# A change to a kernel

A Trainium2 kernel in raw Bass. Each change is traced through the code before it is run; then its result is given, and at the end why.

## The inputs

From the reference program:

~~~python
D_MODEL = 1024
BATCH = 1
SEQ = 512
DEPTH = 2
MEM_LEN = 256
EPS = 1e-6
N_EVEN = (DEPTH + 1) // 2
N_ODD = DEPTH // 2
HEAD_DIM = 64
SWA_Q_HEADS = (D_MODEL // 2) // HEAD_DIM
SWA_KV_HEADS = SWA_Q_HEADS // 4
WINDOW = 128
SWA_Q_COLS = SWA_Q_HEADS * HEAD_DIM
SWA_KV_COLS = SWA_KV_HEADS * HEAD_DIM
SWA_COLS = SWA_Q_COLS + 2 * SWA_KV_COLS
RWKV_HEADS = (D_MODEL // 2) // HEAD_DIM
RWKV_WIDTH = RWKV_HEADS * HEAD_DIM
RWKV_DECAY_RANK = 64
RWKV_A_RANK = 64
RWKV_GATE_RANK = 128
RWKV_COLS = 3 * RWKV_WIDTH + RWKV_DECAY_RANK + RWKV_A_RANK + RWKV_GATE_RANK
RWKV_LN_EPS = 64e-5
EVEN_IN_COLS = SWA_COLS + RWKV_COLS
EVEN_MIX_WIDTH = SWA_Q_COLS + RWKV_WIDTH
GLA_HEADS = 4
GLA_KEY_WIDTH = D_MODEL // 2
GLA_VAL_WIDTH = D_MODEL
GLA_DK = GLA_KEY_WIDTH // GLA_HEADS
GLA_DV = GLA_VAL_WIDTH // GLA_HEADS
GLA_GATE_RANK = 16
GLA_GATE_NORM = 16.0
GLA_CHUNK = 64
ODD_IN_COLS = 2 * GLA_KEY_WIDTH + 2 * GLA_VAL_WIDTH + GLA_GATE_RANK
XA_HEADS = 4
XA_HEAD_DIM = 128
~~~

The reference program's inputs, by name, type and shape:

~~~text
x: float32 [1, 512, 1024]
mem: float32 [1, 256, 1024]
norm_mix: float32 [2, 1024]
norm_xattn: float32 [2, 1024]
norm_moe: float32 [2, 1024]
norm_final: float32 [1024]
ev_w_in: float32 [1, 1024, 2560]
ev_sinks: float32 [1, 8]
ev_mu: float32 [1, 1792]
ev_w0: float32 [1, 512]
ev_w2: float32 [1, 64, 512]
ev_a0: float32 [1, 512]
ev_a2: float32 [1, 64, 512]
ev_g2: float32 [1, 128, 512]
ev_k_k: float32 [1, 512]
ev_k_a: float32 [1, 512]
ev_r_k: float32 [1, 8, 64]
ev_lnx_w: float32 [1, 512]
ev_lnx_b: float32 [1, 512]
ev_w_out: float32 [1, 1024, 1024]
od_w_in: float32 [1, 1024, 3088]
od_gate_up: float32 [1, 16, 512]
od_gate_b: float32 [1, 512]
od_onorm: float32 [1, 256]
od_w_out: float32 [1, 1024, 1024]
mem_norm: float32 [1024]
mem_wk: float32 [1024, 512]
mem_wv: float32 [1024, 512]
xa_wq: float32 [2, 1024, 512]
xa_wo: float32 [2, 512, 1024]
moe_w_group: float32 [2, 1024, 4]
moe_b_group: float32 [2, 4]
moe_w_expert: float32 [2, 1024, 32]
moe_b_expert: float32 [2, 32]
moe_w1: float32 [2, 32, 1024, 512]
moe_w3: float32 [2, 32, 1024, 512]
moe_w2: float32 [2, 32, 512, 1024]
~~~

## The kernel

This version passes the check below. Parts that the changes do not touch are left out, as marked.

~~~python
from contextlib import ExitStack
import concourse.bass as bass
from concourse import mybir
from concourse.alu_op_type import AluOpType as ALU
F32 = mybir.dt.float32
I32 = mybir.dt.int32
U32 = mybir.dt.uint32
ACT = mybir.ActivationFunctionType
AX = mybir.AxisListType
P = 128
SEQ, D, MEM = 512, 1024, 256
KD = D // P
TT = SEQ // P
MT = MEM // P
HD = 64
CH = 128
# ... lines 17 to 23 left out
NEG = -1e30
NG, NE, NX = 4, 8, 32
NR = NG + NX
# ... lines 27 to 33 stand in the diff
PARAMS = {}
NPAR = 0
for _name, _n in (("norm_mix", 16), ("norm_xattn", 16), ("norm_moe", 16), ("norm_final", 8), ("mem_norm", 8),
# ... lines 37 to 40 left out
LOADS = [("ev_kvx", 0), ("ev_q", 2), ("ev_k", 1), ("ev_r", 2), ("ev_v", 0), ("ev_o0", 1), ("ev_o1", 0),
# ... lines 42 to 46 left out
DONE = {"ev_kvx": ("proj_done", 8), "ev_q": ("proj_done", 6), "ev_k": ("proj_done", 12), "ev_r": ("post_v", 2),
        "ev_v": ("proj_done", 20), "ev_o0": ("res_done", 4), "ev_o1": ("res_done", 8),
        "xk": ("proj_done", 24), "xv": ("proj_done", 30), "xq0": ("proj_done", 28), "xo0": ("res_done", 16),
# ... lines 50 to 59 stand in the diff
SCORES = [(1, 0), (1, 1), (0, 0), (0, 1)]
TURN_BANK = (0, 2, 3, 0)
def use_of(name):
    slot, loaded, former = dict(LOADS)[name], 0, None
# ... lines 64 to 69 left out
class Steps:
    def __init__(self, eng, sem):
        self.eng, self.sem, self.n, self.base = eng, sem, 0, 0
    def did(self, ins):
        ins.then_inc(self.sem, 1)
        self.n += 1
    def settle(self):
        self.eng.wait_ge(self.sem, self.base + self.n)
    def then(self, ins):
        self.did(ins)
        self.settle()
    def enter(self, i, per):
        self.outer, self.per = self.base + self.n, per
        self.base, self.n = i * per + self.outer, 0
    def leave(self, trips):
        assert self.n == self.per, (self.n, self.per)
        self.base, self.n = 0, self.outer + trips * self.per
# ... lines 87 to 89 left out
def trunk(nc, a, hrows, out):
    with ExitStack() as ctx:
        KB = 1024
        cursor = [16512]
        def sb(name, shape, dt=F32, at=None):
            size = 4
            for n in shape[1:]:
                size *= n
            if at is None:
                at = cursor[0]
                cursor[0] += -(-size // 32) * 32
            return nc.alloc_sbuf_tensor_at(name, shape, dt, offset=at, align_bytes=4)
        XT = sb("XT", [P, KD, SEQ])
        HT_AT = cursor[0]
        HT = sb("HT", [P, KD, SEQ])
# ... lines 105 to 108 left out
        WORK = cursor[0]
        cursor[0] += 72 * KB
        ident = sb("ident", [P, P])
        ones = sb("ones", [P, P])
        pair = sb("pair", [P, P])
        tri = sb("tri", [P, 2, P])
# ... lines 115 to 118 left out
        bc = sb("bc", [P, 80])
        cst = sb("cst", [P, 2])
        small = sb("small", [P, 10, 8])
        assert cursor[0] <= nc.sbuf_usable_end, cursor[0]
        rs = sb("rs", [P, SEQ], at=WORK + 62 * KB)
        def col(name, k):
            c = PARAMS[name][0] + k
            return par[:, c:c + 1]
# ... lines 127 to 144 left out
        sp = sb("sp", [P, 8, 2 * P], at=S3 + 16 * KB)
# ... lines 146 to 208 left out
        xsq = sb("xsq", [P, KD, SEQ], at=WORK + 24 * KB)
# ... lines 210 to 212 left out
        xq = sb("xq", [P, 4, SEQ], at=WORK + 24 * KB)
# ... lines 214 to 268 stand in the diff
        hs = [sb(f"hs{b}", [P, FF], at=M3 + 12 * KB + 2 * KB * b) for b in range(2)]
        sl = [sb(f"sl{b}", [P, 4, BLK], at=M3 + 16 * KB + KB * b) for b in range(2)]
# ... lines 271 to 273 left out
        ps = ctx.enter_context(nc.psum_tensor("ps", [P, 8, 512], F32))
        s = {n: ctx.enter_context(nc.semaphore(n)) for n in (
# ... lines 276 to 281 left out
            "iv_tl", "iv_tr", "iv_u", "iv_ul", "iv_v", "iv_x", "akv_done", "akv_in", "wt_done", "wt_in", "u_done", "u_in",
# ... lines 283 to 289 stand in the diff
        w_loaded = [ctx.enter_context(nc.semaphore(f"w_loaded{i}")) for i in range(3)]
# ... lines 291 to 293 left out
        def _(sp):
# ... lines 295 to 330 left out
            def up_weights(L, b, e):
                up_half(L, b, e, 0)
                up_half(L, b, e, 1)
            def down_weights(L, b, e):
                sp.dma_start(W4[EXPERT[b] + 2], a["moe_w2"][L][e][0].rearrange("(p k) n -> p k n", p=P)).then_inc(w2_in[b], 16)
            def experts(L, pairs):
# ... lines 337 to 339 left out
                def up(b, i):
                    e = expert(b, i)
                    sp.wait_ge(s["hh_half"], i * 2 + (pairs * 2 + (b + L + 1)))
                    up_half(L, b, e, 0)
                    sp.wait_ge(s["hh_done"], i * 2 + (pairs * 2 + (b + L + 1)))
                    up_half(L, b, e, 1)
                def down(b, i):
# ... lines 347 to 358 stand in the diff
                up(1, 1)
# ... lines 360 to 388 left out
        def _(pool):
# ... lines 390 to 476 left out
            def add_squares(i, squares, width=SEQ):
                acc = squares[:, 0, :]
                for k in range(1, SQUARES_ADDED[i]):
                    pool.wait_ge(s["sq_ready"], KD * i + k + 1)
                    ins = g.tensor_tensor(acc, acc, squares[:, k, :], ALU.add)
                    if k + 1 < SQUARES_ADDED[i]:
                        st.then(ins)
                ins.then_inc(s["sq_added"], 1)
            def odd():
# ... lines 486 to 494 left out
                for c in range(NCH):
# ... lines 496 to 498 left out
                    g.tensor_tensor(yh, yh, grs[:, :, :].unsqueeze(2).broadcast_to([P, 4, 2, CH]), ALU.mult).then_inc(s["g_half"], 1)
                    pool.wait_ge(s["g_half"], c + 1)
# ... lines 501 to 545 stand in the diff
            sc = nc.scalar
            n = {"proj": 0, "norm": 0, "xt": 8}
            act.sem_inc(s["ck_y_in"], 1)
            act.sem_inc(s["y_in"], 1)
# ... lines 550 to 563 left out
            def norm(src, squares, width, early=False):
                for k in range(KD):
                    if early:
                        act.wait_ge(s["xt_ready"], n["xt"] - 7 + k)
                    sc.activation(squares[:, k, :], src[:, k, :], ACT.Square).then_inc(s["sq_ready"], 1)
                n["norm"] += 1
                act.wait_ge(s["sum_ready"], n["norm"])
                if n["norm"] > 1:
                    act.wait_ge(s["h_ready"], 8 * (n["norm"] - 1))
                inverse_root(rs[:, 0:width], ps[:, 7, 0:width], D, 0).then_inc(s["rstd_ready"], 1)
# ... lines 574 to 589 left out
            def even():
# ... lines 591 to 710 left out
                for q in range(4):
                    st.then(sc.activation(memT[:, 2 * q:2 * q + 2, :], ps[:, MEM_BANK[q], :].rearrange("p (k t) -> p k t", k=2), ACT.Copy))
                norm(memT, memN, MEM)
# ... lines 714 to 719 stand in the diff
                off = 4 * (L + 1)
                def exps(h):
                    act.wait_ge(s["sm_max"], off + h + 1)
                    for t in range(TT):
                        q = 4 * (h % 2) + t
                        ins = sc.activation(xp[:, h % 2, t, :], ps[:, 4 + 2 * (h % 2) + t // 2, MEM * (t % 2):MEM * (t % 2) + MEM], ACT.Exp,
                                            bias=snm[:, q:q + 1], scale=P ** -0.5, accum_out=sden[:, q:q + 1])
# ... lines 727 to 750 left out
            def odd():
# ... lines 752 to 773 left out
                with act.Fori(0, NCH) as c:
# ... lines 775 to 778 left out
                    sc.activation(gsq[:, :, :], y, ACT.Square).then_inc(s["g_sq"], 1)
                    sc.activation(HT[:, :, bass.ds(c * CH, CH)], y, ACT.Copy).then_inc(s["g_sq"], 1)
                    act.wait_ge(s["g_sum"], c + 1)
                    act.wait_ge(s["g_out"], c + 1)
# ... lines 783 to 801 stand in the diff
                    act.wait_ge(s["hh_done"], i * 2 + (pairs * 2 + (b + L + 3)))
                    sc.activation(hs[b][:, :].rearrange("p (k q) -> p k q", k=4), ps[:, 2 + b, :].rearrange("p (q k) -> p k q", k=4), ACT.Copy).then_inc(s["hs_in"], 1)
                def gate_hidden(b, i):
                    act.wait_ge(s["hs_turned"], i * 2 + (pairs * 2 + (b + 1)))
                    sc.activation(sl[b][:, :, :], ps[:, 4, :].rearrange("p (f c) -> p f c", f=4)[:, :, 0:BLK], ACT.Silu).then_inc(s["sl_in"], 1)
# ... lines 807 to 836 left out
        def _(pe):
            te = nc.tensor
            n = {"proj": 0, "norm": 0, "xt": 8, "added": 0}
            def mm(o, l, r, first=True, last=True):
                return te.matmul(o, l, r, start=first, stop=last)
# ... lines 842 to 849 left out
            def norm(dst, width):
                pe.wait_ge(s["xt_ready"], n["xt"])
                if n["norm"]:
                    pe.wait_ge(s["rstd_ready"], n["norm"])
                first = SQUARES_ADDED[n["norm"]]
                if first > 1:
                    n["added"] += 1
                    pe.wait_ge(s["sq_added"], n["added"])
                for k in [0] + list(range(first, KD)):
                    if k or first == 1:
                        pe.wait_ge(s["sq_ready"], KD * n["norm"] + k + 1)
                    ins = mm(ps[:, 7, 0:width], ones[:, :], dst[:, k, :], k == 0, k == KD - 1 or first == KD)
                ins.then_inc(s["sum_ready"], 1)
                n["norm"] += 1
            def normed(k):
                pe.wait_ge(s["h_ready"], 8 * (n["norm"] - 1) + k + 1)
# ... lines 866 to 893 left out
            def even():
# ... lines 895 to 1142 left out
                for mt in range(3, KD):
                    half_tile(mt)
                pe.wait_ge(s["post_v"], 2)
# ... lines 1146 to 1151 stand in the diff
                    pe.wait_ge(s["h_ready"], 16)
                    slot = weights("xk")
                    for j in range(4):
                        project(ps[:, n["proj"] % 2, 0:MEM], [(W8[slot][:, k, P * j:P * j + P], memN[:, k, :]) for k in range(KD)])
                slot = weights(f"xq{L}")
                off = 4 * (L + 1)
                base = n["proj"]
# ... lines 1159 to 1210 left out
                pv(2)
# ... lines 1212 to 1219 stand in the diff
                    slot = weights(name)
                    for j in range(4):
                        project(bank(), [(W8[slot][:, k, P * j:P * j + P], HT[:, k, :]) for k in range(KD)],
                                first=name == "od_q" and j == 0)
                for name in ("od_v0", "od_v1"):
                    slot = weights(name)
                    for t in range(TT):
                        project(bank(), [(HT[:, k, t * P:t * P + P], W8[slot][:, k, :]) for k in range(KD)])
                slot = weights("od_gd")
# ... lines 1229 to 1233 left out
                for name in ("od_og0", "od_og1"):
                    slot = weights(name)
# ... lines 1236 to 1266 left out
                pe.wait_ge(s["g_out"], NCH + 1)
# ... lines 1268 to 1280 stand in the diff
                        pe.wait_ge(s["h_taken"], TT * L + t - 1)
                    for k in range(KD):
# ... lines 1283 to 1307 stand in the diff
                        ins = te.transpose(ps[:, k // 4, P * (k % 4):P * (k % 4) + P], xg[:, k * P:k * P + P], ident[:, :])
                    ins.then_inc(s["xg_turned"], 1)
# ... lines 1310 to 1344 left out
                def pair_of_blocks(i, first=False):
# ... lines 1346 to 1350 left out
                    if not first:
                        pe.wait_ge(s["y_in"], i * 2 + (pairs * 2 + 1))
# ... lines 1353 to 1363 stand in the diff
                pe.wait_ge(s["y_in"], (trips + pairs) * 2 + 1)
                pe.wait_ge(s["spread_in"], trips + pairs)
                pe.wait_ge(s["add_in"], (trips + pairs) * 8 + 2)
                pe.sem_inc(s["go"], 1)
# ... lines 1368 to 1390 left out
        def _(dve):
            st = Steps(dve, s["v_step"])
            ve = nc.vector
            n = {"norm": 0, "xt": 8}
            def bcast(ap, shape):
                return ap.broadcast_to(shape)
# ... lines 1397 to 1399 left out
                ve.tensor_copy(XT[:, k, :], ps[:, k, :]).then_inc(s["xt_ready"], 1)
# ... lines 1401 to 1405 left out
            def norm(src, dst, width, gain, first):
                n["norm"] += 1
                dve.wait_ge(s["rstd_ready"], n["norm"])
                for k in range(KD):
                    ve.scalar_tensor_tensor(dst[:, k, :], src[:, k, :], col(gain, first + k), rs[:, 0:width], ALU.mult, ALU.mult).then_inc(s["h_ready"], 1)
# ... lines 1411 to 1415 left out
                    ve.tensor_tensor(XT[:, mt, :], ps[:, 2 + mt % 2, :], XT[:, mt, :], ALU.add).then_inc(s["xt_ready"], 1)
# ... lines 1417 to 1618 left out
            def odd():
# ... lines 1620 to 1643 left out
                with dve.Fori(0, NCH) as c:
                    st.enter(c, 1)
                    dve.wait_ge(s["g_mat"], c + 1)
                    ve.tensor_tensor(gat[:, :, :], ps[:, 1, :].rearrange("p (h t) -> p h t", h=4),
                                     bcast(tri[:, 1, :].unsqueeze(1), [P, 4, CH]), ALU.mult).then_inc(s["g_masked"], 1)
                    dve.wait_ge(s["g_added"], c + 3)
                    st.then(ve.tensor_tensor(gsn[:, :, :], ps[:, 4:6, :].rearrange("p b (h v) -> p (b h) v", h=2), gsn[:, :, :], ALU.add))
                    ve.tensor_tensor(gsn[:, :, :], gsn[:, :, :], bcast(gnext[:, :, bass.ds(c, 1)], [P, 4, 256]), ALU.mult).then_inc(s["g_state"], 1)
# ... lines 1652 to 1750 stand in the diff
                                     sl[b][:, :, :], ALU.mult).then_inc(s["act_in"], 1)
                def pair_of_blocks(i, first=False):
                    gated(0, i)
                    if not first:
                        for k in range(KD):
                            dve.wait_ge(s["added"], i * 8 + (pairs * 8 + (k + 1)))
                            ve.tensor_tensor(XT[:, k, :], ps[:, SUM_BANKS[k % 4], :], XT[:, k, :], ALU.add).then_inc(s["add_in"], 1)
# ... lines 1758 to 1764 stand in the diff
                    pair_of_blocks(i)
                dve.wait_ge(s["add_in"], (trips + pairs) * 8 + 2)
                for k in range(KD):
                    dve.wait_ge(s["added"], (trips + pairs) * 8 + (k + 1))
                    ve.tensor_tensor(XT[:, k, :], ps[:, SUM_BANKS[k % 4], :], XT[:, k, :], ALU.add).then_inc(s["xt_ready"], 1)
# ... lines 1770 to 1798 left out
~~~

## The check

Each version is built for the chip and then run in the instruction-level simulator with its race detector on. The run must end, and the outputs must be finite and agree with the reference within bounds. A version can fail by a data race, a semaphore race, a deadlock, NaN or inf, wrong values, a read of memory that it has not written, or a refusal by the build. The simulator fills memory that was never written with NaN and refuses most reads of bytes that still belong to an earlier tile. The race detector takes semaphore waits and drains, with what follows from them, as order. Queue order serves between TensorE's matmuls and transposes, except in the row-tile case below; on another engine it does not order a compute instruction's write after an earlier compute instruction's read, whatever the distance. It also counts as data races, when nothing orders them, two engines on one PSUM bank and 32-partition quadrant, reads included; two matmuls from different row tiles of one tiling mode into one bank and quadrant; and two Pool instructions in which different Q7 cores both read or both write the same 16 partitions, the cores being counted from each operand's start partition. A wait on an engine's compute instruction covers its earlier compute instructions. Most reads of SBUF or PSUM bytes last written under another tensor's name are refused, padding included.

## Change 1, to the kernel above

~~~diff
--- before.py
+++ after.py
@@ -27,7 +27,7 @@
 BLK = 64
 NBLK = 52
 NPAIR = NBLK // 2
-MIN_TRIPS, MAX_TRIPS = 2 * SEQ // BLK // 2, (2 * SEQ // BLK + NX) // 2
+MIN_TRIPS, MAX_TRIPS = NX // 2, (2 * SEQ // BLK + NX) // 2
 EXPERT = (3, 0)
 FF = 512
 SUM_BANKS = (0, 1, 5, 7)
@@ -50,10 +50,11 @@
         "od_q": ("proj_done", 34), "od_k": ("proj_done", 38), "od_v0": ("proj_done", 42), "od_v1": ("proj_done", 46),
         "od_gd": ("proj_done", 47), "od_og0": ("proj_done", 55), "od_og1": ("proj_done", 59),
         "od_o0": ("res_done", 24), "od_o1": ("res_done", 24), "xq1": ("proj_done", 63), "xo1": ("res_done", 32)}
-PLAN_V = 5
+PLAN_V, PLAN_P = 5, 4
 SCORES_AT, TURN_AT, PV_AT, SUM_AT = (1, 6, 12, 18), (5, 11, 17, 22), (6, 12, 18, 23), (8, 11)
 MEM_BANK = (0, 1, 4, 5)
-SQUARES_ADDED = (1, KD, KD - 1, KD - 1, 4, KD - 1, KD - 1, 4)
+SQUARES_ADDED = (1, KD, KD - 1, 4, KD - 1, 4)
+LOGITS_AT = (3, 5, 7)
 BONUS_BANK = (7, 6, 5, 7)
 GATE_AT = (16, 17, 19, 20)
 LORA_BANK = (2, 3, 4, 5, 6, 7, 2, 3)
@@ -214,55 +215,43 @@
         xo = sb("xo", [P, 4, SEQ], at=WORK + 32 * KB)
         xp = sb("xp", [P, 2, 4, MEM], at=WORK + 40 * KB)
         xpT = [sb(f"xpT{h}", [P, 2, SEQ], at=WORK + (48, 52, 56, 0)[h] * KB) for h in range(4)]
-        wr = sb("wr", [P, KD, NR], at=WORK)
-        hk = sb("hk", [P, TT, D], at=WORK + 4 * KB)
-        lg = sb("lg", [P, TT, NR], at=WORK + 20 * KB)
-        M0 = WORK + 20 * KB + 1024
-        glp = sb("glp", [P, TT, 8], at=M0)
-        g8 = sb("g8", [P, TT, 8], at=M0 + 128)
-        gi8 = sb("gi8", [P, TT, 8], U32, at=M0 + 256)
-        ein = sb("ein", [P, TT, 8], at=M0 + 384)
-        e8 = sb("e8", [P, TT, 8], at=M0 + 512)
-        ei8 = sb("ei8", [P, TT, 8], U32, at=M0 + 640)
-        gidx = sb("gidx", [P, TT], at=M0 + 768)
-        ogh = sb("ogh", [P, TT, 4], at=M0 + 784)
-        gex = sb("gex", [P, TT, 4], at=M0 + 848)
-        pg = sb("pg", [P, TT], at=M0 + 912)
-        dv = sb("dv", [P, TT], at=M0 + 928)
-        ee = sb("ee", [P, TT], at=M0 + 944)
-        gate = sb("gate", [P, TT, 2], at=M0 + 960)
-        eid = sb("eid", [P, TT, 2], at=M0 + 992)
-        M1 = M0 + 1024
-        oh = sb("oh", [P, TT, 2, NX], at=M1)
-        msk = sb("msk", [P, TT, NX], at=M1 + 1024)
-        rk = sb("rk", [P, TT, NX], at=M1 + 1536)
-        cn = sb("cn", [P, NX], at=M1 + 2048)
-        nb = sb("nb", [P, NX], at=M1 + 2176)
-        pend = sb("pend", [P, NX], at=M1 + 2304)
-        pst = sb("pst", [P, NX], at=M1 + 2432)
-        selr = sb("selr", [P, 8], at=M1 + 2560)
-        selp = sb("selp", [P, 8], at=M1 + 2592)
-        rq = sb("rq", [P, 8], at=M1 + 2624)
-        blk = sb("blk", [P, 8], at=M1 + 2656)
-        brk = sb("brk", [P, 8], at=M1 + 2688)
-        idc = sb("idc", [P, 1], I32, at=M1 + 2720)
-        nit = sb("nit", [P, 2], I32, at=M1 + 2752)
-        nitf = sb("nitf", [P, 2], at=M1 + 2760)
-        bei = sb("bei", [P, NBLK], I32, at=M1 + 2816)
-        bef = sb("bef", [P, NBLK], at=M1 + 3072)
-        idx = sb("idx", [P, NPAIR], I32, at=M1 + 3328)
-        slot_gate = sb("slot_gate", [P, NPAIR], at=M1 + 3328 + 256)
-        io = sb("io", [P, SEQ], at=M1 + 4096)
-        M2 = M1 + 4096 + 2048
-        io64 = sb("io64", [P, 8], at=M2)
-        tokid = sb("tokid", [P, TT], at=M2 + 32)
-        rhot = sb("rhot", [P, 8, BLK], at=M2 + 64)
-        bhot = sb("bhot", [P, 8, NBLK], at=M2 + 64 + 2048)
-        cmp = sb("cmp", [P, NBLK * NX], at=M2 + 64 + 4096)
-        bgate = sb("bgate", [P, 8, NBLK], at=M2 + 64 + 4096 + 4 * NBLK * NX)
-        slot_tok = sb("slot_tok", [P, NPAIR], at=M2 + 64 + 4096 + 4 * NBLK * (NX + 8))
+        io = sb("io", [P, SEQ], at=WORK)
+        io64 = sb("io64", [P, 8], at=WORK + 2 * KB)
+        tokid = sb("tokid", [P, TT], at=WORK + 2 * KB + 32)
+        desc = sb("desc", [P, NG], at=WORK + 2 * KB + 64)
+        idc = sb("idc", [P, 1], I32, at=WORK + 2 * KB + 96)
+        wr = sb("wr", [P, KD, NR], at=WORK + 4 * KB)
+        hk = sb("hk", [P, TT, D], at=WORK + 8 * KB)
+        sqm = sb("sqm", [P, 4, SEQ], at=WORK + 24 * KB)
+        LT = sb("LT", [P, SEQ], at=WORK + 62 * KB)
+        mroot = small[:, 9, 0:4]
+        mrs = small[:, 9, 4:8]
+        table = [WORK + 24 * KB]
+        def tab(name, shape, dt=F32):
+            size = 4
+            for n in shape[1:]:
+                size *= n
+            table[0] += -(-size // 32) * 32
+            return sb(name, shape, dt, at=table[0] - -(-size // 32) * 32)
+        lg, lx = tab("lg", [P, TT, NR]), tab("lx", [P, TT, NX])
+        gm, gd = tab("gm", [P, TT]), tab("gd", [P, TT])
+        ogh, gex = tab("ogh", [P, TT, NG]), tab("gex", [P, TT, NG])
+        e8, ei8 = tab("e8", [P, TT, 8]), tab("ei8", [P, TT, 8], U32)
+        pg, dv, ee = tab("pg", [P, TT]), tab("dv", [P, TT]), tab("ee", [P, TT])
+        gate, eid = tab("gate", [P, TT, 2]), tab("eid", [P, TT, 2])
+        oh, msk, nm = tab("oh", [P, TT, 2, NX]), tab("msk", [P, TT, NX]), tab("nm", [P, TT, 2])
+        hot = tab("hot", [P, TT, 2, BLK])
+        ov, ovend, ovst = tab("ov", [P, NX]), tab("ovend", [P, NX]), tab("ovst", [P, NX])
+        selr, selo, rq, rm = tab("selr", [P, 8]), tab("selo", [P, 8]), tab("rq", [P, 8]), tab("rm", [P, 8])
+        blk, brk = tab("blk", [P, 8]), tab("brk", [P, 8])
+        nit, nitf = tab("nit", [P, 2], I32), tab("nitf", [P, 2])
+        bei, bef = tab("bei", [P, NBLK], I32), tab("bef", [P, NBLK])
+        idx = tab("idx", [P, NPAIR], I32)
+        slot_gate, slot_tok = tab("slot_gate", [P, NPAIR]), tab("slot_tok", [P, NPAIR])
+        rhot, comb = tab("rhot", [P, 8, BLK]), tab("comb", [P, 8, 2, NBLK])
+        cmp = tab("cmp", [P, (NBLK - NX) * NX])
         M3 = WORK + 42 * KB
-        assert M2 + 64 + 4096 + 4 * NBLK * (NX + 9) <= M3
+        assert table[0] <= M3
         xg = sb("xg", [P, D], at=M3)
         xgT = sb("xgT", [P, KD, P], at=M3 + 4 * KB)
         ysb = sb("ysb", [P, D], at=M3 + 8 * KB)
@@ -283,7 +272,8 @@
             "g_cs", "g_exp", "g_scaled", "g_copied", "g_turned", "g_tok", "g_mat", "g_masked", "g_y", "g_sq", "g_sum", "g_ln", "g_rs",
             "g_added", "g_state", "g_half", "g_out",
             "mem_in", "mem_turned", "gup_in",
-            "hh_half", "wr_in", "plan_v", "plan_a", "plan_p", "plan_g", "first_in", "slots_in", "h_turned", "h_taken", "h_stored",
+            "hh_half", "wr_in", "mx_in", "mx_sq", "mx_added", "mx_sum", "mx_root", "mx_rs", "logit_done", "lt_in",
+            "plan_v", "plan_a", "plan_p", "plan_g", "slot_hot", "rows_made", "slots_in", "h_turned", "h_taken", "h_stored",
             "xg_turned", "xgT_in", "hh_done", "hs_in", "hs_turned", "sl_in", "act_in", "y_done", "y_in",
             "xg_in", "spread_in", "added", "add_in", "gb_step", "go",
             "f_turned", "f_taken", "out_stored")}
@@ -347,12 +337,9 @@
                     e = expert(b, i)
                     sp.wait_ge(s["y_done"], i * 2 + (pairs * 2 + (b + L + 1)))
                     down_weights(L, b, e)
-                sp.wait_ge(s["first_in"], L + 1)
-                sp.wait_ge(s["plan_p"], 3 * L + 1)
-                e = sp.value_load(bei[0:1, 1:2], min_val=0, max_val=NX - 1)
-                up_weights(L, 1, bass.ds(e, 1))
-                sp.wait_ge(s["xg_in"], pairs * 16 + 16 * (L + 1))
-                down_weights(L, 1, bass.ds(e, 1))
+                sp.wait_ge(s["res_done"], 16 * (L + 1))
+                up_weights(L, 1, slice(1, 2))
+                down_weights(L, 1, slice(1, 2))
                 sp.wait_ge(s["plan_v"], PLAN_V * (L + 1))
                 trips = sp.value_load(nit[0:1, 0:1], min_val=MIN_TRIPS, max_val=MAX_TRIPS)
                 up(0, 1)
@@ -501,45 +488,49 @@
                     g.tensor_tensor(y, y, og[:, :, c * CH:c * CH + CH], ALU.mult).then_inc(s["g_out"], 1)
                     if c + 2 < NCH:
                         copy(c + 2)
-            def moe(L, pairs):
-                pool.wait_ge(s["h_ready"], 8 * (4 + 3 * L))
+            def prepare(L):
+                pool.wait_ge(s["sm_pv"], 8 + 4 * L)
                 st.then(g.iota(io[:, :], pattern=[[1, SEQ]], base=0, channel_multiplier=0, allow_small_or_imprecise_dtypes=True))
                 st.then(g.iota(io64[:, :], pattern=[[64, 8]], base=0, channel_multiplier=0, allow_small_or_imprecise_dtypes=True))
+                st.then(g.iota(desc[:, :], pattern=[[-1, NG]], base=NG, channel_multiplier=0, allow_small_or_imprecise_dtypes=True))
                 g.iota(tokid[:, :], pattern=[[P, TT]], base=1, channel_multiplier=1,
                        allow_small_or_imprecise_dtypes=True).then_inc(s["plan_g"], 1)
-                def gather(column):
-                    st2.then(g.tensor_copy(idc[:, :], column))
+                st.then(g.memset(xg[:, :], 0.0))
+                for k in range(1, KD - 1):
+                    pool.wait_ge(s["mx_sq"], KD * L + k + 1)
+                    g.tensor_tensor(sqm[:, 0, :], sqm[:, 0, :], sqm[:, 1 + (k - 1) % 3, :], ALU.add).then_inc(s["mx_added"], 1)
+                    pool.wait_ge(s["mx_added"], (KD - 2) * L + k)
+            def moe(L, pairs):
+                def gather(column, count):
+                    g.tensor_copy(idc[:, :], column).then_inc(s["gb_step"], 1)
+                    pool.wait_ge(s["gb_step"], count)
                     pool.sem_inc(s["go"], 1)
                     g.indirect_dma_start(out=xg[:, :], out_offset=None, in_=hrows[:, :],
                                          in_offset=bass.IndirectOffsetOnAxis(ap=idc[:, :], axis=0),
                                          bounds_check=SEQ - 1, oob_is_err=False).then_inc(s["xg_in"], 16)
-                st.then(g.memset(xg[:, :], 0.0))
-                st2 = Steps(pool, s["gb_step"])
-                st2.base = pairs + L
                 pool.wait_ge(s["slots_in"], L + 1)
                 pool.wait_ge(s["h_stored"], 16 * TT * (L + 1))
-                gather(idx[:, 0:1])
+                gather(idx[:, 1:2], pairs + 1)
                 pool.wait_ge(s["plan_v"], PLAN_V * (L + 1))
                 trips = pool.value_load(nit[0:1, 0:1], min_val=MIN_TRIPS, max_val=MAX_TRIPS)
-                with pool.Fori(0, trips) as i:
-                    st2.enter(i, 1)
-                    pool.wait_ge(s["xg_in"], (i + (pairs + L + 1)) * 16)
-                    pool.wait_ge(s["xg_turned"], i + (pairs + L + 2))
-                    gather(idx[:, bass.ds(i + 1, 1)])
-                pool.wait_ge(s["xg_in"], (trips + 1 + pairs + L) * 16)
+                with pool.Fori(1, trips) as i:
+                    pool.wait_ge(s["xg_in"], i * 16 + pairs * 16)
+                    pool.wait_ge(s["xg_turned"], i + (pairs + 1))
+                    gather(idx[:, bass.ds(i + 1, 1)], i + (pairs + 1))
+                pool.wait_ge(s["xg_in"], trips * 16 + pairs * 16)
                 pool.sem_inc(s["go"], 1)
                 return trips
             even()
             add_squares(1, memN, MEM)
             add_squares(2, xsq)
+            prepare(0)
+            pairs = moe(0, 0)
             add_squares(3, HT)
-            pairs = moe(0, 0)
-            add_squares(4, HT)
             odd()
-            add_squares(5, xsq)
-            add_squares(6, HT)
+            add_squares(4, xsq)
+            prepare(1)
             moe(1, pairs)
-            add_squares(7, HT)
+            add_squares(5, HT)
         @block.scalar
         def _(act):
             st = Steps(act, s["a_step"])
@@ -714,6 +705,8 @@
                 n["xt"] += 8
             def cross(L):
                 norm(XT, xsq, SEQ, early=True)
+                for o, k, w in ((0, NG, a["moe_w_group"]), (NG, NX, a["moe_w_expert"])):
+                    act.dma_start(wr[:, :, o:o + k], w[L].rearrange("(k p) n -> p k n", p=P)).then_inc(s["wr_in"], 16)
                 if L == 0:
                     for j in range(4):
                         take(mkT[:, j, :], ps[:, n["proj"] % 2, 0:MEM])
@@ -783,19 +776,32 @@
                     inverse_root(grs[:, :, :].rearrange("p h t -> p (h t)"), ps[:, 6, :], 256, 0, s["g_ln"], c + 1).then_inc(s["g_rs"], 1)
                 n["xt"] += 8
             def moe(L, pairs):
-                for o, k, w in ((0, NG, a["moe_w_group"]), (NG, NX, a["moe_w_expert"])):
-                    act.dma_start(wr[:, :, o:o + k], w[L].rearrange("(k p) n -> p k n", p=P)).then_inc(s["wr_in"], 16)
-                norm(XT, HT, SEQ, early=True)
+                for k in range(KD):
+                    act.wait_ge(s["xt_ready"], n["xt"] - 7 + k)
+                    sc.activation(HT[:, k, :], XT[:, k, :], ACT.Copy, scale=col("norm_moe", 8 * L + k)).then_inc(s["mx_in"], 1)
+                    if k >= 4:
+                        act.wait_ge(s["mx_added"], (KD - 2) * L + k - 3)
+                    sc.activation(sqm[:, 0 if k == 0 else 1 + (k - 1) % 3, :], XT[:, k, :], ACT.Square).then_inc(s["mx_sq"], 1)
+                act.wait_ge(s["logit_done"], L + 1)
+                sc.activation(LT[0:NR, :], ps[0:NR, 4, :], ACT.Copy).then_inc(s["lt_in"], 1)
+                act.wait_ge(s["mx_sum"], L + 1)
+                sc.activation(mroot, ps[:, 7, 0:TT], ACT.Sqrt, bias=cst[:, 0:1], scale=1.0 / D).then_inc(s["mx_root"], 1)
+                act.wait_ge(s["mx_rs"], L + 1)
                 for t in range(TT):
                     act.wait_ge(s["h_turned"], TT * L + t + 1)
                     sc.activation(hk[:, t, :].rearrange("p (k q) -> p k q", k=KD),
-                                  ps[:, 2 * (t % 2):2 * (t % 2) + 2, :].rearrange("p b (q k) -> p k (b q)", k=KD), ACT.Copy).then_inc(s["h_taken"], 1)
+                                  ps[:, 2 * (t % 2):2 * (t % 2) + 2, :].rearrange("p b (q k) -> p k (b q)", k=KD), ACT.Copy,
+                                  scale=mrs[:, t:t + 1]).then_inc(s["h_taken"], 1)
                     act.wait_ge(s["h_taken"], TT * L + t + 1)
                     act.dma_start(hrows[t * P:t * P + P, :], hk[:, t, :]).then_inc(s["h_stored"], 16)
                 act.wait_ge(s["plan_v"], PLAN_V * L + 1)
                 sc.activation(gex[:, :, :], gex[:, :, :], ACT.Exp).then_inc(s["plan_a"], 1)
                 act.wait_ge(s["plan_v"], PLAN_V * L + 2)
                 sc.activation(ee[:, :], dv[:, :], ACT.Exp).then_inc(s["plan_a"], 1)
+                for h in range(2):
+                    act.wait_ge(s["rows_made"], 2 * L + h + 1)
+                    ins = sc.activation(xgT[:, 4 * h:4 * h + 4, :], ps[:, h, :].rearrange("p (k c) -> p k c", k=4), ACT.Copy)
+                ins.then_inc(s["xgT_in"], 1)
                 act.wait_ge(s["plan_v"], PLAN_V * (L + 1))
                 trips = act.value_load(nit[0:1, 0:1], min_val=MIN_TRIPS, max_val=MAX_TRIPS)
                 def take_hidden(b, i):
@@ -1146,6 +1152,15 @@
                 pe.wait_ge(s["half_in"], KD)
                 residual(lambda mt: [(W8[slots[mt // 4]][:, k, P * (mt % 4):P * (mt % 4) + P], HT[:, k, :]) for k in range(4, KD)], KD,
                          between=memory)
+            def logits(L, i):
+                if i == 0:
+                    pe.wait_ge(s["wr_in"], 32 * (L + 1))
+                for k in (2 * i, 2 * i + 1):
+                    pe.wait_ge(s["mx_in"], KD * L + k + 1)
+                    r = 64 * (k % 2)
+                    ins = mm(ps[r:r + NR, 4, :], wr[:, k, :], HT[:, k, :], k < 2, k >= KD - 2)
+                if i == 3:
+                    ins.then_inc(s["logit_done"], 1)
             def cross(L):
                 norm(xsq, SEQ)
                 if L == 0:
@@ -1212,8 +1227,11 @@
                 pv(3)
                 wo = weights(f"xo{L}")
                 pe.wait_ge(s["sm_pt"], off + TT)
+                def between(mt):
+                    if mt in LOGITS_AT:
+                        logits(L, LOGITS_AT.index(mt))
                 residual(lambda mt: [(W4[wo][:, k, P * mt:P * mt + P], xo[:, k, :]) for k in range(4)], 4,
-                         ready=lambda k: pe.wait_ge(s["sm_out"], off + k + 1))
+                         ready=lambda k: pe.wait_ge(s["sm_out"], off + k + 1), between=between)
             def odd():
                 norm(HT, SEQ)
                 for name in ("od_q", "od_k"):
@@ -1268,13 +1286,21 @@
                 slots = [weights("od_o0"), weights("od_o1")]
                 residual(lambda mt: [(W8[slots[mt // 4]][:, k, P * (mt % 4):P * (mt % 4) + P], HT[:, k, :]) for k in range(KD)], KD)
             def moe(L, pairs):
-                norm(HT, SEQ)
-                pe.wait_ge(s["wr_in"], 32 * (L + 1))
+                def token_sums(slot, first):
+                    for t in range(TT):
+                        ins = te.matmul(ps[:, 7, t:t + 1], sqm[:, slot, t * P:t * P + P], ones[:, 0:1], start=first and t == 0, stop=False,
+                                        skip_group_check=True)
+                    return ins
+                pe.wait_ge(s["mx_added"], (KD - 2) * (L + 1))
+                token_sums(0, True)
+                logits(L, 3)
+                pe.wait_ge(s["mx_sq"], KD * (L + 1))
+                token_sums(1, False).then_inc(s["mx_sum"], 1)
+                pe.wait_ge(s["lt_in"], 2 * (L + 1))
                 for t in range(TT):
-                    for k in range(KD):
-                        if t == 0:
-                            normed(k)
-                        ins = mm(ps[:, 4, 64 * t:64 * t + NR], HT[:, k, t * P:t * P + P], wr[:, k, :], k == 0, k == KD - 1)
+                    for r in range(2):
+                        h = slice(64 * r, 64 * r + NR)
+                        ins = mm(ps[:, 5 + r, 64 * t:64 * t + NR], LT[h, t * P:t * P + P], ident[h, h])
                 ins.then_inc(s["plan_p"], 1)
                 for t in range(TT):
                     if t >= 2:
@@ -1283,25 +1309,33 @@
                         ins = te.transpose(ps[:, 2 * (t % 2) + k // 4, P * (k % 4):P * (k % 4) + P], HT[:, k, t * P:t * P + P], ident[:, :])
                     ins.then_inc(s["h_turned"], 1)
                 pe.wait_ge(s["plan_v"], PLAN_V * L + 3)
-                for t in range(TT):
-                    for u in range(t + 1):
-                        mm(ps[:, 5, NX * t:NX * t + NX], (tri[:, 0, :] if u == t else ones[:, :]), msk[:, u, :], u == 0, u == t)
+                ins = te.matmul(ps[:, 4, 0:P], tri[:, 0, :], msk[:, :, :].rearrange("p t e -> p (t e)"), start=True, stop=False,
+                                skip_group_check=True)
+                for u in range(TT - 1):
+                    for t in range(u + 1, TT):
+                        ins = te.matmul(ps[:, 4, NX * t:NX * t + NX], ones[:, :], msk[:, u, :], start=False, stop=False, skip_group_check=True)
+                ins.then_inc(s["plan_p"], 1)
                 for u in range(TT):
-                    ins = mm(ps[:, 5, P:P + NX], ones[:, :], msk[:, u, :], u == 0, u == TT - 1)
+                    ins = mm(ps[:, 7, 0:NX], ones[:, :], msk[:, u, :], u == 0, u == TT - 1)
                 ins.then_inc(s["plan_p"], 1)
+                pe.wait_ge(s["h_taken"], TT * (L + 1))
+                pe.wait_ge(s["slot_hot"], L + 1)
+                for k in range(KD):
+                    for t in range(TT):
+                        ins = mm(ps[:, k // 4, P * (k % 4):P * (k % 4) + P], hk[:, t, k * P:k * P + P],
+                                 hot[:, t, :, :].rearrange("p j c -> p (j c)"), t == 0, t == TT - 1)
+                    if k % 4 == 3:
+                        ins.then_inc(s["rows_made"], 1)
                 pe.wait_ge(s["plan_v"], PLAN_V * L + 4)
-                for v, table in enumerate((bhot, bgate)):
-                    for b in range(2):
-                        for i in range(8):
-                            ins = mm(ps[64 * b:64 * b + 64, 6, 32 * v:32 * v + NPAIR], rhot[:, i, :],
-                                     table[:, i, :].rearrange("p (n b) -> p b n", b=2)[:, b, :], i == 0, i == 7)
+                for b in range(2):
+                    for i in range(8):
+                        ins = mm(ps[64 * b:64 * b + 64, 6, 0:2 * NPAIR], rhot[:, i, :],
+                                 comb[:, i, :, :].rearrange("p v (n b) -> p b v n", b=2)[:, b, :, :], i == 0, i == 7)
                 ins.then_inc(s["plan_p"], 1)
-                pe.wait_ge(s["plan_p"], 3 * (L + 1))
+                pe.wait_ge(s["plan_p"], PLAN_P * (L + 1))
                 pe.sem_inc(s["hh_done"], 1)
                 pe.sem_inc(s["hh_half"], 1)
                 pe.sem_inc(s["y_done"], 1)
-                pe.wait_ge(s["plan_v"], PLAN_V * (L + 1))
-                trips = pe.value_load(nit[0:1, 0:1], min_val=MIN_TRIPS, max_val=MAX_TRIPS)
                 def turn_rows(arrived):
                     pe.wait_ge(s["xg_in"], arrived)
                     for k in range(KD):
@@ -1353,11 +1387,12 @@
                         pe.wait_ge(s["spread_in"], i + pairs)
                         add_pair(lambda k: pe.wait_ge(s["add_in"], i * 8 + (pairs * 8 + (k - 1))))
                         pe.wait_ge(s["add_in"], i * 8 + (pairs * 8 + 8))
-                    turn_rows(i * 16 + (pairs * 16 + 16 * (L + 2)))
+                    turn_rows(i * 16 + (pairs * 16 + 16))
                     turn_hidden(1, i)
                     down(0, i)
-                turn_rows(pairs * 16 + 16 * (L + 1))
                 pair_of_blocks(0, first=True)
+                pe.wait_ge(s["plan_v"], PLAN_V * (L + 1))
+                trips = pe.value_load(nit[0:1, 0:1], min_val=MIN_TRIPS, max_val=MAX_TRIPS)
                 with pe.Fori(1, trips) as i:
                     pair_of_blocks(i)
                 down(1, trips - 1)
@@ -1652,99 +1687,106 @@
                     st.leave(NCH)
                 residual()
             def moe(L, pairs):
-                norm(XT, HT, SEQ, "norm_moe", 8 * L)
+                o = 8 + NR * L
+                dve.wait_ge(s["logit_done"], L + 1)
+                ve.tensor_copy(LT[64:64 + NR, :], ps[64:64 + NR, 4, :]).then_inc(s["lt_in"], 1)
+                dve.wait_ge(s["mx_root"], L + 1)
+                ve.reciprocal(mrs, mroot).then_inc(s["mx_rs"], 1)
                 dve.wait_ge(s["plan_g"], L + 1)
-                dve.wait_ge(s["plan_p"], 3 * L + 1)
-                o = 8 + NR * L
-                st.then(ve.memset(glp[:, :, :], NEG))
-                st.then(ve.tensor_tensor(lg[:, :, :], ps[:, 4, 0:256].rearrange("p (t n) -> p t n", t=TT)[:, :, 0:NR],
-                                         bcast(bc[:, o:o + NR].unsqueeze(1), [P, TT, NR]), ALU.add))
-                st.then(ve.tensor_copy(glp[:, :, 0:NG], lg[:, :, 0:NG]))
+                dve.wait_ge(s["mx_rs"], L + 1)
+                dve.wait_ge(s["plan_p"], PLAN_P * L + 1)
+                for r in range(2):
+                    for t in range(TT):
+                        ins = ve.scalar_tensor_tensor(lg[:, t, :], ps[:, 5 + r, 64 * t:64 * t + NR], mrs[:, t:t + 1],
+                                                      lg[:, t, :] if r else bc[:, o:o + NR], ALU.mult, ALU.add)
+                    st.then(ins)
+                groups = lg[:, :, 0:NG]
+                st.then(ve.tensor_reduce(gm[:, :], groups, AX.X, ALU.max))
+                ve.tensor_tensor(gex[:, :, :], groups, bcast(gm[:, :].unsqueeze(2), [P, TT, NG]), ALU.subtract).then_inc(s["plan_v"], 1)
+                st.then(ve.tensor_tensor(ogh[:, :, :], groups, bcast(gm[:, :].unsqueeze(2), [P, TT, NG]), ALU.is_equal))
+                st.then(ve.tensor_tensor(ogh[:, :, :], ogh[:, :, :], bcast(desc[:, :].unsqueeze(1), [P, TT, NG]), ALU.mult))
+                st.then(ve.tensor_reduce(gd[:, :], ogh[:, :, :], AX.X, ALU.max))
+                st.then(ve.tensor_tensor(ogh[:, :, :], ogh[:, :, :], bcast(gd[:, :].unsqueeze(2), [P, TT, NG]), ALU.is_equal))
+                st.then(ve.tensor_scalar(ogh[:, :, :], ogh[:, :, :], -NEG, NEG, ALU.mult, ALU.add))
+                st.then(ve.tensor_tensor(lx[:, :, :].rearrange("p t (g e) -> p t g e", g=NG),
+                                         lg[:, :, NG:NR].rearrange("p t (g e) -> p t g e", g=NG),
+                                         bcast(ogh[:, :, :].unsqueeze(3), [P, TT, NG, NE]), ALU.add))
                 for t in range(TT):
-                    ins = ve.max(g8[:, t, :], glp[:, t, :])
+                    ins = ve.max(e8[:, t, :], lx[:, t, :])
                 st.then(ins)
                 for t in range(TT):
-                    ins = ve.max_index(gi8[:, t, :], g8[:, t, :], glp[:, t, :])
+                    ins = ve.max_index(ei8[:, t, :], e8[:, t, :], lx[:, t, :])
                 st.then(ins)
-                ve.tensor_tensor(gex[:, :, :], lg[:, :, 0:NG], bcast(g8[:, :, 0:1], [P, TT, NG]), ALU.subtract).then_inc(s["plan_v"], 1)
-                st.then(ve.tensor_copy(gidx[:, :].unsqueeze(2), gi8[:, :, 0:1]))
-                st.then(ve.tensor_tensor(ogh[:, :, :], bcast(io[:, 0:NG].unsqueeze(1), [P, TT, NG]),
-                                         bcast(gidx[:, :].unsqueeze(2), [P, TT, NG]), ALU.is_equal))
-                prod = cmp[:, 0:TT * NX].rearrange("p (t e g) -> p t e g", t=TT, e=NE)
-                for g in range(NG):
-                    ins = ve.tensor_tensor(prod[:, :, :, g], lg[:, :, NG + NE * g:NG + NE * g + NE], bcast(ogh[:, :, g:g + 1], [P, TT, NE]), ALU.mult)
-                st.then(ins)
-                st.then(ve.tensor_reduce(ein[:, :, :], prod, AX.X, ALU.add))
-                for t in range(TT):
-                    ins = ve.max(e8[:, t, :], ein[:, t, :])
-                st.then(ins)
-                for t in range(TT):
-                    ins = ve.max_index(ei8[:, t, :], e8[:, t, :], ein[:, t, :])
-                st.then(ins)
-                ve.tensor_tensor(dv[:, :].unsqueeze(2), e8[:, :, 1:2], e8[:, :, 0:1], ALU.subtract).then_inc(s["plan_v"], 1)
                 st.then(ve.tensor_copy(eid[:, :, :], ei8[:, :, 0:2]))
-                st.then(ve.scalar_tensor_tensor(eid[:, :, :], bcast(gidx[:, :].unsqueeze(2), [P, TT, 2]), float(NE), eid[:, :, :], ALU.mult, ALU.add))
                 st.then(ve.tensor_tensor(oh[:, :, :, :].rearrange("p t c e -> p (t c) e"), bcast(io[:, 0:NX].unsqueeze(1), [P, 8, NX]),
                                          bcast(eid[:, :, :].rearrange("p t c -> p (t c)").unsqueeze(2), [P, 8, NX]), ALU.is_equal))
+                ve.tensor_tensor(dv[:, :].unsqueeze(2), e8[:, :, 1:2], e8[:, :, 0:1], ALU.subtract).then_inc(s["plan_v"], 1)
                 ve.tensor_tensor(msk[:, :, :], oh[:, :, 0, :], oh[:, :, 1, :], ALU.add).then_inc(s["plan_v"], 1)
-                dve.wait_ge(s["plan_p"], 3 * L + 2)
-                ve.tensor_copy(rk[:, :, :], ps[:, 5, 0:P].rearrange("p (t e) -> p t e", t=TT))
-                st.then(ve.tensor_copy(cn[:, :], ps[:, 5, P:P + NX]))
-                c8 = cmp[:, 0:NX * 8].rearrange("p (e k) -> p e k", k=8)
-                st.then(ve.tensor_tensor(c8, bcast(cn[:, :].unsqueeze(2), [P, NX, 8]), bcast(io64[:, :].unsqueeze(1), [P, NX, 8]), ALU.is_gt))
-                st.then(ve.tensor_reduce(nb[:, :], c8, AX.X, ALU.add))
-                st.then(ve.tensor_scalar(nb[:, 0:1], nb[:, 0:1], 1.0, None, ALU.max))
-                st.then(ve.tensor_tensor_scan(pend[:, :], ones[:, 0:NX], nb[:, :], 0.0, ALU.mult, ALU.add))
-                st.then(ve.tensor_tensor(pst[:, :], pend[:, :], nb[:, :], ALU.subtract))
-                def experts_of(lo, hi):
-                    ce = cmp[:, 0:(hi - lo) * NX].rearrange("p (b e) -> p b e", e=NX)
-                    st.then(ve.tensor_tensor(ce, bcast(pend[:, :].unsqueeze(1), [P, hi - lo, NX]),
-                                             bcast(io[:, lo:hi].unsqueeze(2), [P, hi - lo, NX]), ALU.is_le))
-                    st.then(ve.tensor_reduce(bef[:, lo:hi], ce, AX.X, ALU.add))
-                    st.then(ve.tensor_scalar(bef[:, lo:hi], bef[:, lo:hi], float(NX - 1), None, ALU.min))
-                    st.then(ve.tensor_copy(bei[:, lo:hi], bef[:, lo:hi]))
-                experts_of(0, 2)
-                dve.sem_inc(s["first_in"], 1)
+                dve.wait_ge(s["plan_v"], PLAN_V * L + 3)
+                st.then(ve.tensor_scalar(nm[:, :, :], msk[:, :, 0:2], -1000.0, 1000.0, ALU.mult, ALU.add))
+                rank = ps[:, 4, 0:P].rearrange("p (t e) -> p t e", t=TT)
+                dve.wait_ge(s["plan_p"], PLAN_P * L + 2)
+                st.then(ve.tensor_tensor(nm[:, :, :], rank[:, :, 0:2], nm[:, :, :], ALU.add))
+                ve.tensor_tensor(hot[:, :, :, :].rearrange("p t j c -> p (t j) c"), bcast(io[:, 0:BLK].unsqueeze(1), [P, 8, BLK]),
+                                 bcast(nm[:, :, :].rearrange("p t j -> p (t j)").unsqueeze(2), [P, 8, BLK]), ALU.is_equal).then_inc(s["slot_hot"], 1)
                 oh8 = oh[:, :, :, :].rearrange("p t c e -> p (t c) e")
                 pe8 = cmp[:, 0:8 * NX].rearrange("p (i e) -> p i e", i=8)
                 for ci in range(2):
-                    ins = ve.tensor_tensor(cmp[:, 0:8 * NX].rearrange("p (t c e) -> p t c e", t=TT, c=2)[:, :, ci, :], oh[:, :, ci, :], rk[:, :, :], ALU.mult)
+                    ins = ve.tensor_tensor(cmp[:, 0:8 * NX].rearrange("p (t c e) -> p t c e", t=TT, c=2)[:, :, ci, :], oh[:, :, ci, :], rank, ALU.mult)
                 st.then(ins)
                 st.then(ve.tensor_reduce(selr[:, :], pe8, AX.X, ALU.add))
-                st.then(ve.tensor_tensor(pe8, oh8, bcast(pst[:, :].unsqueeze(1), [P, 8, NX]), ALU.mult))
-                st.then(ve.tensor_reduce(selp[:, :], pe8, AX.X, ALU.add))
-                r8 = cmp[:, 0:64].rearrange("p (i k) -> p i k", k=8)
-                st.then(ve.tensor_tensor(r8, bcast(selr[:, :].unsqueeze(2), [P, 8, 8]), bcast(io64[:, :].unsqueeze(1), [P, 8, 8]), ALU.is_ge))
-                st.then(ve.tensor_reduce(rq[:, :], r8, AX.X, ALU.add))
-                st.then(ve.tensor_scalar(rq[:, :], rq[:, :], -1.0, None, ALU.add))
-                st.then(ve.tensor_tensor(blk[:, :], selp[:, :], rq[:, :], ALU.add))
-                st.then(ve.scalar_tensor_tensor(brk[:, :], rq[:, :], -float(BLK), selr[:, :], ALU.mult, ALU.add))
-                st.then(ve.tensor_tensor(rhot[:, :, :], bcast(io[:, 0:BLK].unsqueeze(1), [P, 8, BLK]), bcast(brk[:, :].unsqueeze(2), [P, 8, BLK]), ALU.is_equal))
-                st.then(ve.tensor_tensor(bhot[:, :, :], bcast(io[:, 0:NBLK].unsqueeze(1), [P, 8, NBLK]), bcast(blk[:, :].unsqueeze(2), [P, 8, NBLK]), ALU.is_equal))
+                dve.wait_ge(s["plan_p"], PLAN_P * L + 3)
+                c7 = cmp[:, 0:NX * 7].rearrange("p (e k) -> p e k", k=7)
+                st.then(ve.tensor_tensor(c7, bcast(ps[:, 7, 0:NX].unsqueeze(2), [P, NX, 7]), bcast(io64[:, 1:8].unsqueeze(1), [P, NX, 7]), ALU.is_gt))
+                st.then(ve.tensor_reduce(ov[:, :], c7, AX.X, ALU.add))
+                r7 = cmp[:, 0:56].rearrange("p (i k) -> p i k", k=7)
+                st.then(ve.tensor_tensor(r7, bcast(selr[:, :].unsqueeze(2), [P, 8, 7]), bcast(io64[:, 1:8].unsqueeze(1), [P, 8, 7]), ALU.is_ge))
+                ve.tensor_tensor_scan(ovend[:, :], ones[:, 0:NX], ov[:, :], 0.0, ALU.mult, ALU.add)
+                st.then(ve.tensor_reduce(rq[:, :], r7, AX.X, ALU.add))
+                st.then(ve.tensor_tensor(ovst[:, :], ovend[:, :], ov[:, :], ALU.subtract))
+                st.then(ve.tensor_tensor(pe8, oh8, bcast(ovst[:, :].unsqueeze(1), [P, 8, NX]), ALU.mult))
+                st.then(ve.tensor_reduce(selo[:, :], pe8, AX.X, ALU.add))
+                eid8 = eid[:, :, :].rearrange("p t c -> p (t c)")
+                ve.scalar_tensor_tensor(brk[:, :], rq[:, :], -float(BLK), selr[:, :], ALU.mult, ALU.add)
+                ve.tensor_scalar(rm[:, :], rq[:, :], 1.0, None, ALU.min)
+                st.then(ve.scalar_tensor_tensor(selo[:, :], selo[:, :], float(NX - 1), rq[:, :], ALU.add, ALU.add))
+                st.then(ve.tensor_tensor(selo[:, :], selo[:, :], eid8, ALU.subtract))
+                st.then(ve.tensor_tensor(selo[:, :], selo[:, :], rm[:, :], ALU.mult))
+                st.then(ve.tensor_tensor(blk[:, :], selo[:, :], eid8, ALU.add))
+                bhot, bgate = comb[:, :, 0, :], comb[:, :, 1, :]
+                ve.tensor_tensor(rhot[:, :, :], bcast(io[:, 0:BLK].unsqueeze(1), [P, 8, BLK]), bcast(brk[:, :].unsqueeze(2), [P, 8, BLK]), ALU.is_equal)
+                st.then(ve.tensor_tensor(bhot, bcast(io[:, 0:NBLK].unsqueeze(1), [P, 8, NBLK]), bcast(blk[:, :].unsqueeze(2), [P, 8, NBLK]), ALU.is_equal))
                 dve.wait_ge(s["plan_a"], 2 * L + 2)
                 st.then(ve.tensor_reduce(pg[:, :], gex[:, :, :], AX.X, ALU.add))
                 st.then(ve.tensor_scalar(dv[:, :], ee[:, :], 1.0, None, ALU.add))
                 st.then(ve.tensor_tensor(pg[:, :], pg[:, :], dv[:, :], ALU.mult))
                 st.then(ve.reciprocal(gate[:, :, 0:1], pg[:, :].unsqueeze(2)))
                 st.then(ve.tensor_tensor(gate[:, :, 1:2], gate[:, :, 0:1], ee[:, :].unsqueeze(2), ALU.mult))
-                st.then(ve.tensor_tensor(bgate[:, :, :], bhot[:, :, :], bcast(gate[:, :, :].rearrange("p t c -> p (t c)").unsqueeze(2), [P, 8, NBLK]), ALU.mult))
+                st.then(ve.tensor_tensor(bgate, bhot, bcast(gate[:, :, :].rearrange("p t c -> p (t c)").unsqueeze(2), [P, 8, NBLK]), ALU.mult))
                 for t in range(TT):
                     ins = ve.tensor_scalar(bhot[:, 2 * t:2 * t + 2, :], bhot[:, 2 * t:2 * t + 2, :], tokid[:, t:t + 1], None, ALU.mult)
                 ins.then_inc(s["plan_v"], 1)
-                dve.wait_ge(s["plan_p"], 3 * L + 3)
-                st.then(ve.tensor_copy(slot_gate[:, :], ps[:, 6, 32:32 + NPAIR]))
+                more = NBLK - NX
+                ce = cmp[:, 0:more * NX].rearrange("p (b e) -> p b e", e=NX)
+                st.then(ve.tensor_tensor(ce, bcast(ovend[:, :].unsqueeze(1), [P, more, NX]), bcast(io[:, 0:more].unsqueeze(2), [P, more, NX]), ALU.is_le))
+                st.then(ve.tensor_reduce(bef[:, NX:NBLK], ce, AX.X, ALU.add))
+                ve.tensor_copy(bei[:, 0:NX], io[:, 0:NX])
+                st.then(ve.tensor_scalar(bef[:, NX:NBLK], bef[:, NX:NBLK], float(NX - 1), None, ALU.min))
+                ve.tensor_copy(bei[:, NX:NBLK], bef[:, NX:NBLK])
+                st.then(ve.tensor_scalar(cmp[:, 0:8], io[:, 0:8], 2.0, ovend[:, NX - 1:NX], ALU.mult, ALU.is_lt))
+                st.then(ve.tensor_reduce(nitf[:, 0:1], cmp[:, 0:8], AX.X, ALU.add))
+                st.then(ve.tensor_scalar(nitf[:, 0:1], nitf[:, 0:1], float(NX // 2), None, ALU.add))
+                ve.tensor_copy(nit[:, 0:1], nitf[:, 0:1]).then_inc(s["plan_v"], 1)
+                dve.wait_ge(s["plan_p"], PLAN_P * (L + 1))
+                st.then(ve.tensor_copy(slot_gate[:, :], ps[:, 6, NPAIR:2 * NPAIR]))
                 st.then(ve.tensor_scalar(idx[:, :], ps[:, 6, 0:NPAIR], -1.0, None, ALU.add))
                 ve.tensor_copy(slot_tok[:, :], idx[:, :]).then_inc(s["slots_in"], 1)
-                experts_of(2, NBLK)
-                st.then(ve.tensor_scalar(cmp[:, 0:NBLK // 2], io[:, 0:NBLK // 2], 2.0, pend[:, NX - 1:NX], ALU.mult, ALU.is_lt))
-                st.then(ve.tensor_reduce(nitf[:, 0:1], cmp[:, 0:NBLK // 2], AX.X, ALU.add))
-                ve.tensor_copy(nit[:, 0:1], nitf[:, 0:1]).then_inc(s["plan_v"], 1)
+                dve.wait_ge(s["slots_in"], L + 1)
                 dve.wait_ge(s["plan_v"], PLAN_V * (L + 1))
                 trips = dve.value_load(nit[0:1, 0:1], min_val=MIN_TRIPS, max_val=MAX_TRIPS)
                 def take_rows(turned):
                     dve.wait_ge(s["xg_turned"], turned)
                     ve.tensor_copy(xgT[:, :, :], ps[:, 0:2, :].rearrange("p b (k c) -> p (b k) c", k=4)).then_inc(s["xgT_in"], 1)
-                take_rows(pairs + (L + 2))
                 def gated(b, i):
                     dve.wait_ge(s["sl_in"], i * 2 + (pairs * 2 + (b + 1)))
                     ve.tensor_tensor(act_[b][:, :, :], ps[:, 4, :].rearrange("p (f c) -> p f c", f=4)[:, :, BLK:2 * BLK],
@@ -1758,7 +1800,7 @@
                     at = slice(0, 1) if first else bass.ds(i, 1)
                     ve.tensor_scalar(spread[:, :], io[:, :], slot_tok[:, at], slot_gate[:, at],
                                      ALU.is_equal, ALU.mult).then_inc(s["spread_in"], 1)
-                    take_rows(i + (pairs + (L + 3)))
+                    take_rows(i + (pairs + 2))
                     gated(1, i)
                 pair_of_blocks(0, first=True)
                 with dve.Fori(1, trips) as i:
~~~

### Trace

**Step 1. The hunks.**
- Constants: MIN_TRIPS becomes 16; PLAN_P = 4; SQUARES_ADDED loses its two MoE norms; LOGITS_AT is new.
- SBUF: `wr` goes to WORK+4 KB, `hk` to +8 KB, `io` to +0; `sqm` is at +24 KB, `LT` at +62 KB (address of `rs`), the `tab` tables from +24 KB, `mroot`/`mrs` in `small[:, 9]`.
- Semaphores: `first_in` leaves; `mx_*`, `logit_done`, `lt_in`, `slot_hot`, `rows_made` arrive.
- SP: expert 1's weights load after `res_done`.
- Pool: `prepare` is split off; the first gather takes column 1.
- ACT: unnormalised HT, squares, `LT`, `hk` scaled by `mrs`, first `xgT`.
- PE: logits within the residual, bank 4; token sums, bank 7; turned logits, banks 5 and 6; ranks, bank 4; counts, bank 7; first rows, banks 0 and 1; slots, bank 6.
- DVE: new routing plan; `take_rows` shifts.

**Step 2. Norm counts.** The remaining norms are even, memory, cross 0, odd, cross 1, final. (1, 8, 7, 4, 7, 4) is the old tuple without entries 3 and 6. Pool calls `add_squares` 1 to 5 in that order.

**Step 3. Square ring.** ACT writes k = 0 to slot 0 and k = 1..7 to slots 1,2,3,1,2,3,1. Can k = 4 overwrite slot 1 too early? It waits `mx_added` 6L+1, the add of k = 1; k = 7 waits 6L+4, the add of k = 4. Pool adds k = 1..6, each after `mx_sq` 8L+k+1 and its own former add. k = 7 is never added by Pool: `token_sums(1, False)` reads slot 1 after `mx_sq` 8(L+1). All eight squares count once. In bank 7 only t = 0 has start; the Trainium skill's PSUM page says this clears the bank's bits, so t = 1..3 overwrite and the second set adds.

**Step 4. Does the interleaving lock?** At mt = 7 PE needs `mx_in` 8L+6, hence XT block 5, whose residual was issued earlier. At k = 6 ACT needs the add of k = 3, which needs square 3. Pool needs only `sm_pv` 8+4L, which equals `off`+4 and so fits four heads; its increment is in left-out lines. No cycle appears.

**Step 5. Logits.** Even k go to partitions 0:36 and odd k to 64:100 of bank 4. Starts at k = 0 and k = 1 clear different quadrants. Can ACT and DVE read bank 4 together? ACT reads quadrants 0 and 1, DVE quadrants 2 and 3, which the PSUM page allows. `lt_in` rises by two per layer and PE waits for both. The turned matmuls use rows 0:36 into bank 5 and rows 64:100 into bank 6, so the two row tiles never share a bank. `ident[h, h]` is an identity in both places.

**Step 6. Old data under these writes.** Banks 2 and 3 still hold residuals that DVE reads: the last `xt_ready` leads to ACT's `mx_in`, and `logits(L, 3)` waits for all eight before the transposes. `LT` overlies `rs`: DVE's reads of `rs` precede `h_ready`, the query projection and all of this. `io` overlies `xpT[3]`: Pool's `sm_pv` wait closes that if the fourth count is head 3. `xg` overlies `xp`, read earlier by the transposes. `lg` overlies `sqm`: DVE waits `plan_p` 4L+1, after both token sums. Whether `wr` at +4 KB meets a live cross tensor is in left-out lines.

**Step 7. Routing values.** `desc` is 4,3,2,1, so a tie keeps the first group. The mask gives 0 or -1e30, so `ei8` is a global expert index. Ranks: one start writes all 128 columns with `tri`, then u < t adds `ones`; this equals the old sum. For an overflow token `blk` = ovst + 31 + rq, and with rq = 0 it is the expert itself. At most 16 overflow blocks arise from 1024 assignments, so trips stay at or below 24. `cmp` needs 256, 224 or 640 elements and holds 640. The tables total about 15 KB of 18.

**Step 8. DVE hazards.** `gex`, `dv`, the scan, `brk`, `rm` and `rhot` are not settled one by one. Each is followed by a settled instruction, whose wait covers earlier ones, before its reader; `msk` is covered by `plan_v` 5L+3. `mrs` is read only after `mx_rs`. `c7` is reduced and settled before `r7` overwrites `cmp`.

**Step 9. Ranks, counts and rows in PSUM.** Bank 4 is rewritten after `lt_in`; bank 7 after `plan_v` 5L+3, behind `mx_root`. Rows go to banks 0 and 1 after all `h_taken`. `hk[:, t, kP:...]` holds features 8j+k, the order of the old gathered transpose, so `xgT` keeps its layout. Unmatched slots yield zeros.

**Step 10. Bank 6.** `nit` is now signalled before `slot_gate` and `idx` are copied from bank 6, and PE no longer waits `plan_v` 5(L+1) before the first pair. Can PE rewrite bank 6 under that read? `turn_rows` waits `xg_in` 16·pairs+16, whose gather waits `slots_in`, so `down(0, 0)` is ordered. The matmuls before it are partly left out; the printed reads place them in banks 2, 3 and 4. Ranks in bank 4 were read before `plan_v` 5L+4, which PE waits for.

**Step 11. Gather counts.** Layer 0: the first gather makes `gb_step` 1; at i = 1 Pool waits `xg_in` 16 and `xg_turned` 2. The old first `take_rows` also expected 2, so an initial 1 is implied. For 16 trips, i = 15 waits 240 and 16, then issues gather 16; the last turn waits 256. Layer 1 starts with `pairs` in place of the old `pairs + L`, matching one gather less per layer. `xgT_in` remains trips+1: ACT's one, then DVE's, which follow a PE turn. `bei` and `comb` both place block 1 at expert 1.

**Step 12. SP and operand legality.** At `res_done` 16(L+1) all the dense weights up to xo have been read, so slots 0..2 are free. `slice(1, 2)` followed by `[0]` works like the former `ds`. Pool touches no PSUM. Copy with a [P, 1] scale matches the ScalarE page's affine. The `comb` operand has free shape 2 by 26 against 52 flat columns; the counts agree, though the Trainium skill does not say how the builder checks shapes.

**Step 13. Weighing.** No printed line yields a fault. The riskiest new access is PE's reuse of bank 6 after DVE's slot reads, closed by `turn_rows` waiting `xg_in` behind `slots_in`. The remaining doubt is in the unseen placement near `wr` and in `small[:, 9]`. The forecast is that the version passes.

Verdict before the run: it passes the check (chance of passing: 77 in 100).

### Result

The version passed the check. It also gave the right result on a Trainium2 chip.

## Why change 1 passed

A near version failed with a data race:

~~~text
RaceCondition: Single-core race (core 0)
READ(slot_tok_199) without proper synchronization with prior op WRITE(slot_tok_199) which is DVE instruction #433, but this READ is only synchronized with DVE instructions through #432.
Prior Instruction I-6497 : DVE TensorCopy wait:S[v_step]>=155 out=[dt.float32@slot_tok_199_set:[[26, 128], [1, 26]]] in=[dt.int32@idx_197_set:[[26, 128], [1, 26]]]  update:S[slots_in]++1
[cut]
~~~

From that version to this one:

~~~diff
--- before.py
+++ after.py
@@ -1782,4 +1782,5 @@
                 st.then(ve.tensor_scalar(idx[:, :], ps[:, 6, 0:NPAIR], -1.0, None, ALU.add))
                 ve.tensor_copy(slot_tok[:, :], idx[:, :]).then_inc(s["slots_in"], 1)
+                dve.wait_ge(s["slots_in"], L + 1)
                 dve.wait_ge(s["plan_v"], PLAN_V * (L + 1))
                 trips = dve.value_load(nit[0:1, 0:1], min_val=MIN_TRIPS, max_val=MAX_TRIPS)
~~~

The fragile place is DVE's first read of `slot_tok`. `ve.tensor_copy(slot_tok[:, :], idx[:, :])` is the last plan instruction and only increments `slots_in`. Soon after, `ve.tensor_scalar(spread[:, :], io[:, :], slot_tok[:, at], slot_gate[:, at],` reads it on the same engine.

In the old kernel at least two things ordered that pair. The `plan_v` increment on `nit` came after the copy, and `take_rows(pairs + (L + 2))` waited for a turn whose gather waited for `slots_in`. Now `nit` is signalled before the copy, ACT makes the first `xgT`, and PE turns rows only after the first hidden block. The `plan_v` wait therefore stops short of `slot_tok`, and `st.then` on `idx` settles one instruction short.

The near version's message says this: the write is DVE #433, updating `slots_in`, and the read is synchronized only through #432. The reader is likely the first `spread`; the message does not name it. The added `dve.wait_ge(s["slots_in"], L + 1)` covers #433. Later trips also follow a `take_rows` behind a gather.

The rule, from the check and the message, is that queue order does not order a DVE read after a DVE write. The VectorE page agrees that the DRAIN is no such fence, but measured stale scalars only in consecutive ops. The near version on a chip: not run.

The trace in hindsight. The outcome was reached without the deciding access. Step 10 saw that `nit` is "now signalled before" the slot copies, but followed only the PSUM reads to `turn_rows`. Step 8's list of unsettled DVE writes omits `slot_tok`, and step 13 ranked PE's later PSUM reuse as riskiest, where the near run broke on `slot_tok`.

Recounted: at i = 15 Pool waits 240 and 16; the last turn waits 256; `xgT_in` stays trips+1.

The placement of `wr` and the fourth `sm_pv` count rested on left-out lines, as did the hidden-block matmuls in step 10. The simulator pass settles these for the checker; the separate chip run shows only a right result.

To carry over. When a completion signal moves ahead of the last plan write, or the wait that carried it is removed, check that writer's own later DVE reads, scalar operands included, for a wait that covers that exact instruction.
